# A change to a kernel

A Trainium2 kernel in Tile. Each change is traced through the code before it is run; then its result is given, and at the end why.

## The inputs

From the reference program:

~~~python
D_MODEL = 1024
BATCH = 1
SEQ = 256
DEPTH = 2
N_EVEN = (DEPTH + 1) // 2
N_ODD = DEPTH // 2
N_NORMS = 6
D_FF = ((8 * D_MODEL // 3 + 127) // 128) * 128
FFN_RES = 0.5
SB_HEADS = 8
SB_HEAD_DIM = 64
SB_WIDTH = SB_HEADS * SB_HEAD_DIM
SB_BLOCK = 128
CONV_CH = D_MODEL // 2
CONV_WIDTH = 31
EVEN_IN = 3 * SB_WIDTH + 2 * CONV_CH
EVEN_OUT = SB_WIDTH + CONV_CH
GLA_HEADS = 4
GLA_KEY = D_MODEL // 2
GLA_VAL = D_MODEL
GLA_DK = GLA_KEY // GLA_HEADS
GLA_DV = GLA_VAL // GLA_HEADS
GATE_RANK = 16
GATE_TAU = 16.0
GLA_CHUNK = 64
ODD_IN = 2 * GLA_KEY + 2 * GLA_VAL + GATE_RANK
NORM_EPS = 1e-6
DEPTH_2 = 1
N_HEADS_A = 8
HEAD_DIM_A = 64
ROT_DIM = HEAD_DIM_A // 4
ROPE_THETA = 500000.0
N_HEADS_IDX = 8
HEAD_DIM_IDX = 64
TOPK_MAX = 256
Q_BLOCK = 128
N_HEADS_R = 4
HEAD_DIM_RK = 128
HEAD_DIM_RV = 256
RET_CHUNK = 128
RET_THETA = 10000.0
D_FF_2 = 2816
NEG = -1e30
D_IN = sum(SPLIT_SIZES)
_drawn_inputs = setup_inputs
def setup_inputs(seed=0):
    out = dict(first_inputs(seed))
    for name, value in second_inputs(seed + 1).items():
        if name != "x":
            out[name + "_2"] = value
    return out
def setup_inputs(seed=0):
    import zlib
    import numpy as np
    out = dict(_drawn_inputs(seed))
    spreads = {}
    factors = {'conv_ln_b': 3.476,
     'gla_b_gate': 8.0,
     'b_ada_2': 8.0,
     'norm1_w_2': 8.0,
     'gn_w_2': 8.0,
     'norm2_w_2': 8.0,
     'final_norm_w_2': 2.85}
    for name, (base, spread) in spreads.items():
        noise = np.random.default_rng([zlib.crc32(name.encode()), seed]).standard_normal(out[name].shape)
        drawn = base * np.exp(spread * noise) if base else spread * noise
        out[name] = __import__('jax').numpy.asarray(drawn.astype(out[name].dtype))
    for name, factor in factors.items():
        out[name] = (out[name] * factor).astype(out[name].dtype)
    return out
~~~

## The kernel

This version passes the check below. Parts that the changes do not touch are left out, as marked.

~~~python
from contextlib import ExitStack
import numpy as np
import concourse.bass as bass
import concourse.tile as tile
from concourse import mybir
from concourse._compat import with_exitstack
F32 = mybir.dt.float32
F32R = mybir.dt.float32r
U8 = mybir.dt.uint8
AF = mybir.ActivationFunctionType
ALU = mybir.AluOpType
AX = mybir.AxisListType.X
S = 256
D = 1024
FF = 2816
NJ = FF // 256
EPS = 1e-6
NEG = -1e30
CW = 31
WCH = 1024
NRAW = 4
NS4 = 28
NS2 = 16
NH = 3
TB = (5, 6)
KO = (0, 4, 1, 5, 2, 6, 3, 7)
TD, TP, TC = (3, 2), 3, ((5, 6), (4, 6), (3, 6), (4, 6))
PRE = (1, 1, 2)
PRT = ((0, 0, 0), (1, 0, 0))
PRF = (0, 0, 2)
CT, CS = (2, 2), (0, 1)
CU = (0, 1, 2)
DEPTH = (14, (12, 9), (10, 10), (10, 10))
NT = 2
LO, CL = ((1, 0), (1, 1)), 1
SV = 3
NA = 3
LC = (1, 2, 1, 2, 2, 2, 2, 2)
NW = 8
KS = (1, 3, 5, 7)
TE = (2, 0, 4, 4)
HL = ((1, 1),)
W2 = dict(qa=0, ka=512, va=1024, iq=1536, ik=2048, iw=2112, qr=2120, kr=2632,
          vr=3144, gr=4168, ga=5192, gb=6216)
def constants():
# ... lines 46 to 81 left out
    c["c_rot"] = np.stack([np.tile(cos, (2, 1)), np.tile(sin, (2, 1))], 1)
    lg = np.log(np.float32(1.0) - np.float32(2.0) ** (-5.0 - np.arange(4, dtype=np.float32))).astype(np.float32)
# ... lines 84 to 92 left out
def weight_plan(a):
    plan = []
    def cols(name, w, c0, n, k0=0, nk=8):
        plan.append((name, w[k0 * 128:(k0 + nk) * 128, c0:c0 + n].rearrange("(k p) c -> p k c", p=128), nk, n))
    def tall(name, w, c0):
        for k0 in (0, 4):
            cols(name, w, c0, 256, k0, 4)
    def wide(name, w, c0=0, n=1024, nk=8):
        for cc in range(c0, c0 + n, 512):
            for k0 in range(0, nk, 2):
                cols(name, w, cc, 512, k0, 2)
    def tail(name, w):
        for k0 in range(0, 8, 2):
            for cc in (0, 512):
                cols(name, w, cc, 512, k0, 2)
    def ffn(wa, wb, b0, wo):
        for j in range(NJ + 1):
            if j == 0:
                for k0 in (0, 4):
                    cols("fa", wa, 0, 256, k0, 4)
                    cols("fb", wb, b0, 256, k0, 4)
            elif j < NJ:
                tall("fa", wa, j * 256)
                tall("fb", wb, b0 + j * 256)
            for i in range(2 if 0 < j <= NJ - NH else 2 * NH if j == NJ else 0):
                cols("fo", wo, 0, 1024, 2 * (min(j - 1, NJ - NH)) + i, 1)
# ... lines 119 to 163 left out
    def __init__(self, xh, xl):
        self.h, self.l = xh, xl
        self.r = None
        self.rb = None
@with_exitstack
def block_kernel(ctx: ExitStack, tc: tile.TileContext, a: dict, out: bass.AP, upto: int = 99):
    nc = tc.nc
    pe, act, dve, pool = nc.tensor, nc.scalar, nc.vector, nc.gpsimd
    const = ctx.enter_context(tc.tile_pool(name="const", bufs=1))
    raws = ctx.enter_context(tc.tile_pool(name="raws", bufs=NRAW))
    sm = ctx.enter_context(tc.tile_pool(name="sm", bufs=4))
    wk = ctx.enter_context(tc.tile_pool(name="wk", bufs=1))
    ps = ctx.enter_context(tc.tile_pool(name="ps", bufs=8, space=bass.MemoryType.PSUM))
    ctx.enter_context(tc.manual_schedule())
    def pb():
        return ps.tile([128, 512], F32, tag="pb", name="pb")
    def pp():
        return [pb(), pb()]
    def x8(shape, dt=F32R, name="x8"):
        return wk.tile(shape, dt, tag="x8", name=name, bufs=4)
    def s4(shape, dt=F32, name="s4"):
        return wk.tile(shape, dt, tag="s4", name=name, bufs=NS4)
    def s2(shape, dt=F32, name="s2"):
        return wk.tile(shape, dt, tag="s2", name=name, bufs=NS2)
# ... lines 188 to 191 left out
    def feed_dma(n):
        while pos["dma"] < min(n, len(plan)):
            i = pos["dma"]
            _, src, nk, n_ = plan[i]
            r = raws.tile([128, WCH], F32, tag="raw", name="raw")
            nc.sync.dma_start(r[:, :nk * n_].rearrange("p (k c) -> p k c", k=nk), src)
            raw_t[i] = r
            pos["dma"] += 1
    def feed_cv(n, lo_on=dve):
        while pos["cv"] < min(n, len(plan)):
# ... lines 202 to 218 left out
            pos["cv"] += 1
    def nxt(*names, ahead=True):
        i = pos["use"]
        for d_, nm in enumerate(names):
            assert plan[i + d_][0] == nm, (plan[i + d_][0], nm)
        n = i + len(names)
        feed_cv(max(n, min(i - 1 + pos["depth"], pos["cv"] + len(names) + 1)) if ahead else n)
        pos["use"] += len(names)
        for _ in names:
            for f in list(side):
                f()
        r = [cv_t.pop(i + d_) for d_ in range(len(names))]
        return r if len(r) > 1 else r[0]
    def catch_up(n, lo_on=dve):
        feed_cv(min(pos["use"] - 1 + pos["depth"], pos["cv"] + n), lo_on)
    def mm3(o, lh, ll, rh, rl, start, stop):
        pe.matmul(o, lh, rh, start=start, stop=False)
        pe.matmul(o, lh, rl, start=False, stop=False)
        pe.matmul(o, ll, rh, start=False, stop=stop)
    def tsl(t):
        return slice(t * 128, (t + 1) * 128)
    rows = const.tile([128, 3, 128], F32, name="rows")
    cols_ = const.tile([128, 3, 128], F32, name="cols")
    ident = const.tile([128, 128], F32, name="ident")
    ones = const.tile([128, 128], F32, name="ones")
    h = const.tile([128, 2, D], F32, name="h")
# ... lines 245 to 254 left out
    eps = const.tile([128, 1], F32, name="eps")
    dve.memset(eps, EPS)
    mhalf = const.tile([128, 4], F32, name="mhalf")
    dve.memset(mhalf, -0.5)
    def row_load(b, r0, src):
        pool.dma_start(rows[r0:r0 + src.shape[0], b, :], src)
    def col_load(b, n):
        p0 = pb()
        pe.transpose(p0[:, :n], rows[:n, b, :], ident[:n, :n])
        dve.tensor_copy(cols_[:, b, :n], p0[:, :n])
    def late_rows():
        row_load(2, 0, a["norm1_w_2"].rearrange("(k p) -> k p", p=128))
        row_load(2, 8, a["norm2_w_2"].rearrange("(k p) -> k p", p=128))
        row_load(2, 16, a["c_2"].rearrange("o (k p) -> (o k) p", p=128))
        row_load(2, 24, a["conv_dw_b"].rearrange("o (k p) -> (o k) p", p=128))
        row_load(2, 28, a["conv_ln_g"].rearrange("o (k p) -> (o k) p", p=128))
        row_load(2, 32, a["conv_ln_b"].rearrange("o (k p) -> (o k) p", p=128))
        row_load(2, 36, a["b_ada_2"].rearrange("(k p) -> k p", p=128))
        row_load(1, 0, a["conv_dw_w"][0].rearrange("w (k p) -> (w k) p", p=128))
    def gcol(l, n):
        c0 = (l * 6 + n) * 8
        return cols_[:, 0, c0:c0 + 8]
    def brow(src):
        t = s4([128, D], name="brow")
        pool.dma_start(t, bass.AP(tensor=src.tensor, offset=src.offset, ap=[[0, 128], [1, D]]))
        return t
    def rsqrt1(eng, ss, m, neps):
        v = sm.tile([128, 1], F32, tag="rs_v", name="rs_v")
        y = sm.tile([128, 1], F32, tag="rs_y", name="rs_y")
        eng.tensor_scalar(v, ss[:, 0:1], ss[:, 1:2], neps, op0=ALU.add, op1=ALU.add)
        eng.tensor_scalar(v, v, 4.0 ** -m, None, op0=ALU.mult)
        pool.tensor_tensor(y, v, mhalf[:, :1], op=ALU.pow)
        return y
    def rsqrtn(v, n):
        y = sm.tile([128, n], F32, tag="rn_y", name="rn_y")
        pool.tensor_tensor(y, v, mhalf[:, :n], op=ALU.pow)
        return y
    def sumsq1(ss, i, src, scale=1.0):
        sq = s2([128, 512], name="sq")
        act.activation(sq, src, AF.Square, scale=scale, accum_out=ss[:, i:i + 1])
    def sumsq(src2):
        ss = sm.tile([128, 2], F32, tag="ss", name="ss")
        for i in range(2):
            sumsq1(ss, i, src2[i])
        return ss
    def add_normed(t, f, gb, m, rin=None):
        tm = [s2([128, 512], name="tm") for _ in range(2)]
        def gain(i):
            g_ = gb[:, i * 512:(i + 1) * 512]
            if rin is None:
                dve.tensor_tensor(tm[i], f[i], g_, op=ALU.mult)
            else:
                dve.scalar_tensor_tensor(tm[i], in0=f[i], scalar=rin, in1=g_, op0=ALU.mult, op1=ALU.mult)
        def add(i):
            hv = h[:, t, i * 512:(i + 1) * 512]
            dve.scalar_tensor_tensor(hv, in0=tm[i], scalar=r, in1=hv, op0=ALU.mult, op1=ALU.add)
        ss = sm.tile([128, 2], F32, tag="ss", name="ss")
# ... lines 312 to 320 left out
    def add_gated(t, f, g):
        for i in range(2):
            hv = h[:, t, i * 512:(i + 1) * 512]
            tm = s2([128, 512], name="tm")
            dve.tensor_tensor(tm, f[i], g[:, i * 512:(i + 1) * 512], op=ALU.mult)
            dve.tensor_tensor(hv, hv, tm, op=ALU.add)
            if i == 0:
                yield
    def h_trans(nz, t, halves):
        if 0 in halves:
            nz.p = pp()
        for i in halves:
            for k in range(4):
                c0 = i * 512 + k * 128
                pe.transpose(nz.p[i][:, k * 128:(k + 1) * 128], h[:, t, c0:c0 + 128], ident)
    class Lazy:
        early = False
        def __init__(self, g):
            self.g = g
            self.x = Norm(x8([128, 8, S], name="xh"), x8([128, 8, S], name="xl"))
            self.x.r = [None, None]
        def trans(self, t, halves=(0, 1)):
            h_trans(self, t, halves)
        def spread(self, t=0):
            pass
        def evac(self, t):
            for k in KO:
                self.evac1(t, k)
        def evac1(self, t, k):
                x, sl = self.x, tsl(t)
                pk = self.p[k // 4][:, (k % 4) * 128:(k % 4 + 1) * 128]
                gk = self.g[:, k:k + 1]
                act.activation(x.h[:, k, sl], pk, AF.Copy, scale=gk)
                dve.scalar_tensor_tensor(x.l[:, k, sl], in0=pk, scalar=gk, in1=x.h[:, k, sl],
                                         op0=ALU.mult, op1=ALU.subtract)
        def scale(self, t):
            ss = sumsq([h[:, t, :512], h[:, t, 512:]])
            self.x.r[t] = rsqrt1(pool, ss, 5, D * EPS)
        def rows(self):
            p = pb()
            for t in range(2):
                pe.transpose(p[:, tsl(t)], self.x.r[t].to_broadcast([128, 128]), ident)
            self.x.rb = s2([128, S], name="rb")
            dve.tensor_copy(self.x.rb, p[:, :S])
    class Shifted:
        early = True
        def __init__(self, g, shift, fill):
            self.g, self.sh, self.fill = g, shift, fill
            self.x = Norm(x8([128, 8, S], name="xh"), x8([128, 8, S], name="xl"))
        def trans(self, t, halves=(0, 1)):
            h_trans(self, t, halves)
            if 1 not in halves:
                return
            self.r = rsqrt1(dve, sumsq([h[:, t, :512], h[:, t, 512:]]), 5, D * EPS)
            self.pg = [s2([128, 4, 128], name="pg") for _ in range(2)]
            for k in range(8):
                act.activation(self.pg[k // 4][:, k % 4], self.p[k // 4][:, (k % 4) * 128:(k % 4 + 1) * 128], AF.Copy,
                               scale=self.g[:, k:k + 1])
        def spread(self, t=0):
            if t:
                self.late = self.fill[1]()
            self.q = pb()
            pe.transpose(self.q[:, :128], self.r.to_broadcast([128, 128]), ident)
        def evac(self, t):
            x, sl = self.x, tsl(t)
            rb = self.q[:, None, :128]
            def scaled(k0, k1):
                v = self.pg[k0 // 4][:, k0 % 4:k0 % 4 + k1 - k0]
                dve.tensor_tensor(v, v, rb.to_broadcast([128, k1 - k0, 128]), op=ALU.mult)
# ... lines 390 to 399 left out
            (self.late if t else self.fill[0]())()
        def scale(self, t):
            pass
        def rows(self):
            pass
# ... lines 405 to 410 left out
        for _ in fin(0):
# ... lines 412 to 426 left out
        for _ in f1:
# ... lines 428 to 430 left out
    def rows_T(t, src, xh, xl, halves=(0, 1)):
        sl = tsl(t)
        p = {i: pb() for i in halves}
        for i in halves:
            for k in range(4):
                pe.transpose(p[i][:, k * 128:(k + 1) * 128], src[:, (4 * i + k) * 128:(4 * i + k + 1) * 128], ident)
        for i in halves:
            pk = p[i].rearrange("p (k c) -> p k c", k=4)
            act.activation(xh[:, 4 * i:4 * i + 4, sl], pk, AF.Copy)
            dve.tensor_tensor(xl[:, 4 * i:4 * i + 4, sl], pk, xh[:, 4 * i:4 * i + 4, sl], op=ALU.subtract)
    def split_sb(hi, lo, full):
        act.activation(hi, full, AF.Copy)
        dve.tensor_tensor(lo, full, hi, op=ALU.subtract)
    def wproj2(o, chs, x):
        for i in range(2):
            cs = slice(i * 128, (i + 1) * 128)
            for half in range(2):
                for k in range(4):
                    kk = 4 * half + k
                    mm3(o[:, i * S:(i + 1) * S], chs[half][0][:, k, cs], chs[half][1][:, k, cs],
                        x.h[:, kk], x.l[:, kk], kk == 0, kk == 7)
    def wp(name, x):
        p = pb()
        wproj2(p, nxt(name, name), x)
        return p
    def two(z):
        return z.rearrange("p (c s) -> p c s", c=2)
    def bc2(z):
        return z[:, None, :].to_broadcast([128, 2, S])
    def smm(o, t, ch, k0, nk, xh, xl):
        for k in range(ch[0].shape[1]):
            kk = k0 + k
            mm3(o, xh[:, kk, tsl(t)], xl[:, kk, tsl(t)], ch[0][:, k], ch[1][:, k], kk == 0, kk == nk - 1)
    def sproj(o, name, xh, xl, nk=8):
        for k0 in range(0, nk, 2):
            ch = nxt(name)
            for t in range(2):
                smm(o(t), t, ch, k0, nk, xh, xl)
    def sproj_ab(o, name, xh, xl, nk=8, mid=None):
        chs = nxt(*[name] * (nk // 2), ahead=mid is None)
        for t in range(2):
            for i, ch in enumerate(chs):
                if t == 0 and i == nk // 2 - 1 and mid:
                    mid.trans(1, [0])
                smm(o(t), t, ch, 2 * i, nk, xh, xl)
            if t == 0 and mid:
                mid.trans(1, [1])
                mid.evac(1)
                mid.scale(1)
                catch_up(CU[2])
# ... lines 481 to 485 left out
        def bank(t, n):
            f[t][n] = f[t][n] or pb()
            return f[t][n]
        def one(t, n, i):
            smm(bank(t, n), t, chs[i][n], 2 * i, 8, xh, xl)
# ... lines 491 to 509 left out
        def pieces():
            i0 = len(chs)
            cs = nxt(*[name] * (2 * (4 - i0)), ahead=False)
            for i in range(i0, 4):
                chs[i] = cs[2 * (i - i0):2 * (i - i0) + 2]
            return lambda t: [(lambda n=n, i=i: one(t, n, i)) for n in range(2) for i in todo[t][n]]
        return f, part, pieces
    mod = const.tile([128, 48], F32, name="mod")
    part = const.tile([128, 192], F32, name="part")
    sc = const.tile([128, 8], F32, name="sc")
    ada = {"i": 0, "acc": None}
    w_ada = a["w_ada_2"]
    NAD = 96
# ... lines 523 to 544 left out
    def ada_sum():
        if "fold" in ada:
            p = pb()
            pe.matmul(p[:, :192], ada.pop("fold"), part, start=True, stop=True)
            pv = p[:, :192].rearrange("p (c g) -> p c g", g=4)
            for g in range(4):
                ps_ = slice(32 * g, 32 * g + 32)
                dve.tensor_tensor(mod[ps_], pv[ps_, :, g], cols_[ps_, 2, 36:84], op=ALU.add)
    def gate_row(c0):
        g = s4([128, D], name="gate")
        def products(n):
            p = pb()
            for k in range(4):
                c = c0 + 4 * n + k
                pe.transpose(p[:, k * 128:(k + 1) * 128], mod[:, c:c + 1].to_broadcast([128, 128]), ident)
            return lambda: act.activation(g[:, n * 512:(n + 1) * 512], p, AF.Copy)
        return g, [lambda: products(0), lambda: products(1)]
# ... lines 562 to 564 left out
        def split_h(u):
            hh, hl = s2([128, 2, S], F32R, name="hh"), s2([128, 2, S], F32R, name="hl")
            split_sb(hh, hl, u)
            return hh, hl
# ... lines 569 to 598 left out
        def fpart(j, i, ch, t, n):
            hh, hl = hp[j]
            cs = slice(n * 512, (n + 1) * 512)
            mm3(f[t][n], hh[:, i, tsl(t)], hl[:, i, tsl(t)], ch[0][:, 0, cs], ch[1][:, 0, cs],
                j == 0 and i == 0, j == NJ - 1 and i == 1)
# ... lines 604 to 639 left out
        def pieces(t):
            def part(j, n):
                for i in range(2):
                    fpart(j, i, cho[2 * (j - NJ + NH) + i], t, n)
            return [(lambda j=j, n=n: part(j, n)) for n in range(2) for j in range(NJ - NH, NJ)]
        return f, pieces
    def even_mixer(nz):
# ... lines 647 to 703 left out
        def conv_some(n=None, m=TP):
            if n is None:
                n = TD[len(calls) % len(TD)]
                calls.append(n)
            for q, n_ in ((dq, n), (aq, m)):
                for _ in range(min(n_, len(q))):
                    tap(*q.pop(0))
# ... lines 711 to 731 left out
        qT, kT = s4([128, 4, S], name="qT"), s4([128, 4, S], name="kT")
        st = {}
        def qk(c, mid=()):
            p = wp("hq", x)
            for f in mid:
                f()
            dve.scalar_tensor_tensor(qT[:, 2 * c:2 * c + 2], in0=two(p), scalar=0.125, in1=bc2(x.rb),
                                     op0=ALU.mult, op1=ALU.mult)
            p = wp("hk", x)
            dve.tensor_tensor(kT[:, 2 * c:2 * c + 2], two(p), bc2(x.rb), op=ALU.mult)
        def logits(hp, pz, last):
            for i in range(2):
                pe.matmul(pz[i][:, :384], idr, zmask, start=True, stop=False)
            for c0, c1, s_ in ((0, 256, 0), (256, 384, 128)):
                for i in range(2):
                    o = 64 * i
                    pe.matmul(pz[i][:, c0:c1], kT[o:o + 64, hp, s_:s_ + 128], qT[o:o + 64, hp, s_:],
                              start=False, stop=last and c0 > 0)
        def z_(hp):
            pz = pp()
            logits(hp, pz, True)
            st[hp] = pz
        def e_(hp):
            pz = st[hp]
            e = s4([128, 2, 384], name="ze")
            for i in range(2):
                act.activation(e[:, i], pz[i][:, :384], AF.Abs)
            act.activation(e, e, AF.Exp, scale=-1.0)
            act.activation(e, e, AF.Ln, bias=1.0)
            conv_some(TE[hp], 0)
            for i in range(2):
                dve.scalar_tensor_tensor(e[:, i], in0=pz[i][:, :384], scalar=0.0, in1=e[:, i],
                                         op0=ALU.max, op1=ALU.add)
            st[hp] = pz, e
        def c_(hp):
            pz, e = st[hp]
            w = s4([128, 2, 384], name="zw")
            logits(hp, pz, False)
            for i in range(2):
                pe.matmul(pz[i][:, 0:256], ntri, e[:, i, 0:256], start=False, stop=False)
                pe.matmul(pz[i][:, 128:256], nones, e[:, i, 256:384], start=False, stop=False)
                pe.matmul(pz[i][:, 256:384], ntri, e[:, i, 256:384], start=False, stop=True)
            for i in range(2):
                act.activation(w[:, i], pz[i][:, :384], AF.Exp)
            st[hp] = w
        def o_(hp):
            w = st.pop(hp)
            po = pb()
            for i in range(2):
                o = 64 * i
                hs = slice((2 * hp + i) * 64, (2 * hp + i + 1) * 64)
                pe.matmul(po[o:o + 64, 0:256], v[:, 0, hs], w[:, i, :256], start=True, stop=False)
                pe.matmul(po[o:o + 64, 128:256], v[:, 1, hs], w[:, i, 256:], start=False, stop=True)
            act.activation(mh[:, hp], po[:, :S], AF.Copy)
            dve.tensor_tensor(ml[:, hp], po[:, :S], mh[:, hp], op=ALU.subtract)
        pm, pq = [], []
        def conv_mean():
            pm.append(pb())
            for c in range(4):
                pe.matmul(pm[0][:, :S], mean1, y[:, c], start=c == 0, stop=c == 3)
            for c in range(4):
                dve.tensor_tensor(y[:, c], y[:, c], pm[0][:, :S], op=ALU.subtract)
                act.activation(y2[:, c], y[:, c], AF.Square)
        def conv_var():
# ... lines 796 to 804 left out
            dve.scalar_tensor_tensor(t, in0=t, scalar=0.5, in1=rs, op0=ALU.mult, op1=ALU.mult)
            dve.scalar_tensor_tensor(rs, in0=t, scalar=1.5, in1=rs, op0=ALU.subtract, op1=ALU.mult, reverse0=True)
            for c in range(4):
                dve.tensor_tensor(y[:, c], y[:, c], rs, op=ALU.mult)
            for c in range(4):
                act.activation(y2[:, c], y[:, c], AF.Silu, scale=cols_[:, 2, 28 + c:29 + c],
                               bias=cols_[:, 2, 32 + c:33 + c])
                split_sb(mh[:, 4 + c], ml[:, 4 + c], y2[:, c])
        def z01():
            for hp in range(2):
                z_(hp)
                e_(hp)
# ... lines 817 to 832 left out
        conv_some(99, 99)
        part(HL, True)
        y2 = s4([128, 4, S], name="y2")
        c_(2)
# ... lines 837 to 843 left out
    def odd_mixer(nz):
        x = nz.x
        pos["depth"] = DEPTH[2][1]
        sc_ = s4([128, 2, 4, 128], name="scores")
        sx = s2([128, 4, 128], name="cross")
        v = [s4([128, D], name="v") for _ in range(2)]
        def evac_v(pv, n):
            for t in range(2):
                act.activation(v[t][:, n * 512:(n + 1) * 512], pv[t], AF.Copy, scale=x.r[t])
        pv = pp()
        sproj_ab(lambda t: pv[t], "gv", x.h, x.l, mid=nz)
        evac_v(pv, 0)
        sel = s2([128, 8, 128], U8, name="sel")
# ... lines 857 to 868 left out
        pool.memset(sc_, 0.0)
        pl = pb()
        ch = nxt("gl")
        for k in range(8):
            mm3(pl[:16, :S], ch[0][:, k], ch[1][:, k], x.h[:, k], x.l[:, k], k == 0, k == 7)
        act.preload_act_table_set("natural_log_exp_and_others")
        qT, kT = s4([128, 4, S], name="qT"), s4([128, 4, S], name="kT")
        def qk(c):
            p = wp("gq", x)
            if c == 0:
                nz.rows()
                dve.tensor_tensor(glr[:16], pl[:16, :S], x.rb[:16], op=ALU.mult)
            dve.scalar_tensor_tensor(qT[:, 2 * c:2 * c + 2], in0=two(p), scalar=128 ** -0.5, in1=bc2(x.rb),
                                     op0=ALU.mult, op1=ALU.mult)
            p = wp("gk", x)
            dve.tensor_tensor(kT[:, 2 * c:2 * c + 2], two(p), bc2(x.rb), op=ALU.mult)
        qk(0)
        lev = s2([128, 2, 256], F32R, name="lev")
        act.activation(lev, lr, AF.Copy)
        act.activation(sel, sf, AF.Copy)
        del lr, sf
        pu = pp()
        for t in range(2):
            pe.matmul(pu[t], glr[:17, tsl(t)], wg[:17], start=True, stop=True)
        ge = s4([128, 2, 512], name="ge")
        for t in range(2):
            act.activation(ge[:, t], pu[t], AF.Abs)
        act.activation(ge, ge, AF.Exp, scale=-1.0)
        act.activation(ge, ge, AF.Ln, bias=1.0)
        for t in range(2):
# ... lines 899 to 902 left out
        def keep_level(l, p):
            for t in range(2):
                dve.copy_predicated(sc_[:, t], sel[:, l:l + 1].to_broadcast([128, 4, 128]),
                                    p[t].rearrange("p (h c) -> p h c", h=4))
        cs, last = s4([128, 4, S], name="cs"), s4([128, 4, S], name="last")
        exs = {}
        def gate_sums():
            for t in range(2):
                p = pp()
                for hd in range(4):
                    o = p[hd // 2][:, (hd % 2) * 256:(hd % 2 + 1) * 256]
                    hs = slice(hd * 128, (hd + 1) * 128)
                    pe.matmul(o, gh[:, t, hs], lev[:, t], start=True, stop=False)
                    pe.matmul(o, gl[:, t, hs], lev[:, t], start=False, stop=True)
                for i in range(2):
                    pv = p[i].rearrange("p (h l c) -> p h l c", h=2, l=2)
                    act.activation(cs[:, 2 * i:2 * i + 2, tsl(t)], pv[:, :, 0], AF.Copy)
                    act.activation(last[:, 2 * i:2 * i + 2, tsl(t)], pv[:, :, 1], AF.Exp)
        def halves(z, n):
            z = z.rearrange("p h s -> p (h s)").rearrange("p (b u i) -> p b u i", u=2, i=n)
            return z[:, :, 0], z[:, :, 1]
        def with_qk(e, n, eng):
            (e0, e1), k0, q1 = halves(e, n), halves(kT, n)[0], halves(qT, n)[1]
            eng.tensor_tensor(e0, e0, k0, op=ALU.mult)
            eng.tensor_tensor(e1, e1, q1, op=ALU.mult)
        def decay(l):
# ... lines 929 to 931 left out
            ex = exs[l // 2][:, l % 2]
            (e0, e1), (c0, c1) = halves(ex, n), halves(cs, n)
            mid = c0[:, :, n - 1:n].to_broadcast([128, 512 // n, n])
            pool.tensor_tensor(e0, mid, c0, op=ALU.subtract)
            if l:
                pool.tensor_tensor(e1, c1, mid, op=ALU.subtract)
# ... lines 938 to 942 left out
        def level(l):
            p = pp()
            if l == 8:
                e = last
                for hd in range(4):
                    pe.matmul(p[0][:, hd * 128:(hd + 1) * 128], e[:, hd, :128], e[:, hd, 128:], start=True, stop=True)
                act.activation(sx.rearrange("p h c -> p (h c)"), p[0], AF.Copy)
                return
            e = exs[(l - 1) // 2][:, (l - 1) % 2] if l else None
            if l == 1:
                for t in range(2):
                    for hd in range(4):
                        c0 = t * 128
                        pe.matmul(p[0][0:64, (4 * t + hd) * 64:(4 * t + hd + 1) * 64], e[:, hd, c0:c0 + 64],
                                  e[:, hd, c0 + 64:c0 + 128], start=True, stop=True)
                act.activation(sc_[0:64, :, :, 64:128], p[0][0:64].rearrange("p (t h c) -> p t h c", t=2, h=4), AF.Copy)
                return
            for t in range(2):
                for hd in range(4):
                    o = p[t][:, hd * 128:(hd + 1) * 128]
                    if l == 0:
                        pe.matmul(o, kT[:, hd, tsl(t)], qT[:, hd, tsl(t)], start=True, stop=True)
                    else:
                        pe.matmul(o, e[:, hd, tsl(t)], e[:, hd, tsl(t)], start=True, stop=True)
            keep_level(l, p)
        sr = [s4([128, D], name="sr") for _ in range(2)]
        def evac_r(pv, n, *ts):
            for t in ts:
                act.activation(sr[t][:, n * 512:(n + 1) * 512], pv[t], AF.Silu, scale=x.r[t])
        def gain_r(n, *ts):
            for t in ts:
                rv = sr[t][:, n * 512:(n + 1) * 512].rearrange("p (h c) -> p h c", h=2)
                pool.tensor_tensor(rv, rv, gn[:, None, :].to_broadcast([128, 2, 256]), op=ALU.mult)
        gate_sums()
        level(0)
        steps = [lambda: decay(0), lambda: with_qk(last, 128, dve), lambda: decay(1), lambda: decay(2), lambda: level(1),
                 lambda: decay(3), lambda: level(8), lambda: level(2), lambda: level(3), lambda: decay(4),
                 lambda: level(4), lambda: decay(5), lambda: level(5), lambda: decay(6), lambda: level(6)]
        cuts = list(LC)
        def some_steps():
            for _ in range(cuts.pop(0) if cuts else 0):
                steps.pop(0)()
        side.append(some_steps)
        pv = pp()
        sproj(lambda t: pv[t], "gv", x.h, x.l)
        evac_v(pv, 1)
        pv = pp()
        sproj(lambda t: pv[t], "gr", x.h, x.l)
        evac_r(pv, 0, 0, 1)
        side.remove(some_steps)
# ... lines 993 to 995 left out
        oh, ol = x8([128, 8, S], name="oh"), x8([128, 8, S], name="ol")
        po = [pp(), pp()]
        def pov(t, hd):
            return po[t][hd // 2][:, (hd % 2) * 256:(hd % 2 + 1) * 256]
        rn, oy = [], [s4([128, D], name="oy") for _ in range(2)]
        for t in range(2):
            for hd in range(4):
                vs = slice(hd * 256, (hd + 1) * 256)
                if t:
                    pe.matmul(pov(t, hd), sx[:, hd], v[0][:, vs], start=True, stop=False)
                pe.matmul(pov(t, hd), sc_[:, t, hd], v[t][:, vs], start=not t, stop=True)
            ss = sm.tile([128, 4], F32, tag="ss4", name="ss4")
            for hd in range(4):
                sq = s2([128, 512], name="sq")
                act.activation(sq[:, :256], pov(t, hd), AF.Square, accum_out=ss[:, hd:hd + 1])
            v2 = sm.tile([128, 4], F32, tag="v4", name="v4")
            dve.tensor_scalar(v2, ss, 1.0 / 256, EPS, op0=ALU.mult, op1=ALU.add)
            rn.append(rsqrtn(v2, 4))
            if t == 0:
                gain_r(0, 0, 1)
        def gated(t, n):
            for hd in (2 * n, 2 * n + 1):
                vs = slice(hd * 256, (hd + 1) * 256)
                dve.scalar_tensor_tensor(oy[t][:, vs], in0=pov(t, hd), scalar=rn[t][:, hd:hd + 1], in1=sr[t][:, vs],
                                         op0=ALU.mult, op1=ALU.mult)
        pv1 = pp()
        chs = nxt(*["gr"] * 4)
        for t in range(2):
# ... lines 1024 to 1037 left out
    def second(nz):
# ... lines 1039 to 1043 left out
        for t in range(2):
            pv = pp()
            for i, ch in enumerate(chs):
                smm(pv[0], t, ch, 2 * i, 8, x.h, x.l)
# ... lines 1048 to 1066 left out
        nc.sync.dma_start(rope, a["c_rope"])
        nc.sync.dma_start(causal, a["c_causal"])
        nc.sync.dma_start(rot, a["c_rot"])
        turned = [s2([128, 2, S], name="turned") for _ in range(2)]
        for z in turned:
            pool.memset(z, 0.0)
        turns = []
        def rope_in(p):
            m, n = p.shape[0], p.shape[1]
            xs = s2([128, 2, S], name="xs")
            act.activation(xs[:m, :n], p, AF.Copy)
            pf = turned[len(turns) % 2]
            turns.append(1)
            for b in (0, 64):
                src = b if m == 128 else 0
                pool.dma_start(pf[b:b + 8, :n], xs[src + 8:src + 16, :n])
                pool.dma_start(pf[b + 8:b + 16, :n], xs[src:src + 8, :n])
            if m == 64:
                pool.dma_start(xs[64:128, :n], xs[0:64, :n])
            return xs, pf
        def roped(dst, xs):
            xs, pf = xs
            n = dst.shape[1]
            t1 = s2([128, 2, S], name="rt1")
            t2 = s2([128, 2, S], name="rt2")
            dve.tensor_tensor(t1[:, :n], xs[:, :n], rope[:, 0:1].to_broadcast([128, n, S]), op=ALU.mult)
            dve.tensor_tensor(t2[:, :n], pf[:, :n], rope[:, 1:2].to_broadcast([128, n, S]), op=ALU.mult)
            dve.tensor_tensor(dst, t1[:, :n], t2[:, :n], op=ALU.add)
        iqT, ikT, iws = s4([128, 4, S], name="iqT"), s2([128, S], name="ikT"), s2([128, 2, 8], name="iws")
        ch = nxt("ik")
        p = pp()
        for k in range(8):
            mm3(p[0][:72, :S], ch[0][:, k], ch[1][:, k], x.h[:, k], x.l[:, k], k == 0, k == 7)
        iwT = s2([128, S], name="iwT")
        dve.tensor_scalar(iwT[64:72], p[0][64:72, :S], float(np.float32(8 ** -0.5)), None, op0=ALU.mult)
        xk = rope_in(p[0][:64, None, :S])
        xq = rope_in(two(wp("iq", x)))
        for t in range(2):
            pe.transpose(p[1][:, t * 8:(t + 1) * 8], iwT[64:72, tsl(t)], ident[64:72, 64:72])
        dve.tensor_copy(iws, p[1][:, :16].rearrange("p (t h) -> p t h", t=2))
        xq1 = wp("iq", x)
        roped(ikT[:, None, :], xk)
        xq1 = rope_in(two(xq1))
        kb = s2([128, 2, S], name="kb")
        tasks = []
        def index_scores(t):
            n = (t + 1) * 128
            scr = s2([128, S], name="score")
            def scores(hq):
                p = pp()
                rl = s2([128, 2, S], name="relu")
                for i in range(2):
                    o = 64 * i
                    pe.matmul(p[i][:, :n], iqT[o:o + 64, hq, tsl(t)], ikT[o:o + 64, :n], start=True, stop=True)
                for i in range(2):
                    act.activation(rl[:, i, :n], p[i][:, :n], AF.Relu, scale=0.125)
                    w = iws[:, t, 2 * hq + i:2 * hq + i + 1]
                    if hq == 0 and i == 0:
                        dve.tensor_scalar(scr[:, :n], rl[:, i, :n], w, 0.0, op0=ALU.mult, op1=ALU.add)
                    else:
                        dve.scalar_tensor_tensor(scr[:, :n], in0=rl[:, i, :n], scalar=w, in1=scr[:, :n],
                                                 op0=ALU.mult, op1=ALU.add)
            def top8():
                m8 = sm.tile([128, 8], F32, tag="m8", name="m8")
                dve.max(out=m8, in_=scr[:, :n])
                dve.match_replace(out=scr[:, :n], in_to_replace=m8, in_values=scr[:, :n], imm_value=-3e38)
            def keep():
                dve.tensor_scalar(kb[:, t, :n], scr[:, :n], -2e38, NEG, op0=ALU.is_gt, op1=ALU.mult)
                dve.tensor_tensor(kb[:, t, n - 128:n], kb[:, t, n - 128:n], causal, op=ALU.min)
            def diag():
                dve.tensor_tensor(scr[:, n - 128:n], scr[:, n - 128:n], causal, op=ALU.add)
            return [(lambda hq=hq: scores(hq)) for hq in range(4)] + [diag] + [top8] * 8 + [keep]
        ta, tb = index_scores(0), index_scores(1)
        for i in range(len(ta)):
            tasks += [tb[i], ta[i]]
        def some_tasks(n=NT):
            for _ in range(min(n, len(tasks))):
                tasks.pop(0)()
        qk = {}
        for c in range(2):
            for nm_ in ("rq", "rk"):
                px = two(wp(nm_, x))
                if len(qk) == 0:
                    roped(iqT[:, 0:2], xq)
                elif len(qk) == 1:
                    roped(iqT[:, 2:4], xq1)
                    side.append(some_tasks)
                t1 = s2([128, 2, S], name="rt1")
                t2 = s2([128, 2, S], name="rt2")
                dve.tensor_tensor(t1, px, rot[:, 0:1].to_broadcast([128, 2, S]), op=ALU.mult)
                dve.tensor_tensor(t2, px, rot[:, 1:2].to_broadcast([128, 2, S]), op=ALU.mult)
                o = s2([128, 2, S], name=nm_)
                pool.tensor_tensor(o[:, 0], t1[:, 0], t2[:, 1], op=ALU.subtract)
                pool.tensor_tensor(o[:, 1], t2[:, 0], t1[:, 1], op=ALU.add)
                qk[nm_, c] = o
        for c in range(2):
            nc.sync.dma_start(dec[c], a["c_dec"][:, 2 * c:2 * c + 2])
        for n in range(2):
            if n:
                pv = pp()
                sproj(lambda t: pv[t], "rv", x.h, x.l)
                for t in range(2):
                    act.activation(vr[t][:, n * 512:(n + 1) * 512], pv[t], AF.Copy)
            rsc = dec[n]
            p = pp()
            q_, k_ = qk["rq", n], qk["rk", n]
            for c0, c1, sk, sq in ((0, 256, slice(0, 128), slice(0, 256)), (256, 384, slice(128, 256), slice(128, 256))):
                for u in range(2):
                    for i in range(2):
                        o = 64 * i
                        pe.matmul(p[i][:, c0:c1], k_[o:o + 64, u, sk], q_[o:o + 64, u, sq], start=u == 0, stop=u == 1)
            for i in range(2):
                dve.tensor_tensor(rsc[:, i], p[i][:, :384], rsc[:, i], op=ALU.mult)
        gw = brow(a["gn_w_2"])
        sg = [s4([128, D], name="sgr") for _ in range(2)]
        for n in range(2):
            pv = pp()
            sproj(lambda t: pv[t], "rg", x.h, x.l)
            for t in range(2):
                sv = sg[t][:, n * 512:(n + 1) * 512]
# ... lines 1187 to 1189 left out
        def ret_out(t):
            po = pp()
            for hd in range(4):
                o = po[hd // 2][:, (hd % 2) * 256:(hd % 2 + 1) * 256]
                vs = slice(hd * 256, (hd + 1) * 256)
                w = dec[hd // 2][:, hd % 2]
                if t:
                    pe.matmul(o, w[:, 128:256], vr[0][:, vs], start=True, stop=False)
                    pe.matmul(o, w[:, 256:384], vr[1][:, vs], start=False, stop=True)
                else:
                    pe.matmul(o, w[:, 0:128], vr[0][:, vs], start=True, stop=True)
            pov = [po[hd // 2][:, (hd % 2) * 256:(hd % 2 + 1) * 256] for hd in range(4)]
            bs = sm.tile([128, 4, 6], F32, tag="bs", name="bs")
            mv = sm.tile([128, 4, 2], F32, tag="mv", name="mv")
            for hd in range(4):
                dve.bn_stats(bs[:, hd], pov[hd])
            for hd in range(4):
                dve.bn_aggr(mv[:, hd], bs[:, hd])
            v4 = sm.tile([128, 4], F32, tag="v4", name="v4")
            dve.tensor_scalar(v4, mv[:, :, 1], EPS, None, op0=ALU.add)
            r = rsqrtn(v4, 4)
            nmr = sm.tile([128, 4], F32, tag="nmr", name="nmr")
            dve.scalar_tensor_tensor(nmr, in0=mv[:, :, 0], scalar=-1.0, in1=r, op0=ALU.mult, op1=ALU.mult)
            oy = s4([128, D], name="oy")
            for hd in range(4):
                vs = slice(hd * 256, (hd + 1) * 256)
                act.activation(oy[:, vs], pov[hd], AF.Identity, scale=r[:, hd:hd + 1], bias=nmr[:, hd:hd + 1])
            dve.tensor_tensor(oy, oy, sg[t], op=ALU.mult)
            return oy
        qT, kT = s4([128, 4, S], name="qT"), s4([128, 4, S], name="kT")
        oy = []
        for c in range(2):
            p = wp("qa", x)
            if c:
                roped(qT[:, 0:2], xq)
            xq = rope_in(two(p))
            oy.append(ret_out(c))
            p = wp("ka", x)
            if c:
                roped(kT[:, 0:2], xk)
            xk = rope_in(two(p))
        side.remove(some_tasks)
        some_tasks(99)
        mh, ml = s4([128, 4, S], F32R, name="mh"), s4([128, 4, S], F32R, name="ml")
        lgs = {}
        def logits(hq, t):
            n = (t + 1) * 128
            p = pp()
            for i in range(2):
                o = 64 * i
                pe.matmul(p[i][:, :n], qT[o:o + 64, hq, tsl(t)], kT[o:o + 64, hq, :n], start=True, stop=True)
            lg = s2([128, 2, S], name="logit")
            for i in range(2):
                dve.scalar_tensor_tensor(lg[:, i, :n], in0=p[i][:, :n], scalar=0.125, in1=kb[:, t, :n],
                                         op0=ALU.mult, op1=ALU.add)
            nm = sm.tile([128, 2], F32, tag="nm", name="nm")
            dve.tensor_reduce(nm, lg[:, :, :n], axis=AX, op=ALU.max, negate=True)
            lgs[hq, t] = lg, nm
        def probs(hq, t):
            n = (t + 1) * 128
            lg, nm = lgs[hq, t]
            su = sm.tile([128, 2], F32, tag="su", name="su")
            for i in range(2):
                act.activation(lg[:, i, :n], lg[:, i, :n], AF.Exp, bias=nm[:, i:i + 1], accum_out=su[:, i:i + 1])
            ri = sm.tile([128, 2], F32, tag="ri", name="ri")
            dve.reciprocal(ri, su)
            for i in range(2):
                pool.tensor_scalar(lg[:, i, :n], lg[:, i, :n], ri[:, i:i + 1], None, op0=ALU.mult)
        pts = {}
        def probs_T(hq, t):
            n = (t + 1) * 128
            lg, _ = lgs.pop((hq, t))
            if t == 0:
                pts[hq] = s4([128, 2, 384], name="pT")
            w = pts[hq]
            pt = two(pb())
            for i in range(2):
                for b in range(t + 1):
                    pe.transpose(pt[:, i, b * 128:(b + 1) * 128], lg[:, i, b * 128:(b + 1) * 128], ident)
            if t == 0:
                act.activation(w[:, :, :128], pt[:, :, :128], AF.Copy)
            else:
                act.activation(w[:, :, 128:], pt[:, :, :n], AF.Copy)
        def att_out(hq):
            w = pts.pop(hq)
            po = pb()
            for i in range(2):
                o = 64 * i
                hs = slice((2 * hq + i) * 64, (2 * hq + i + 1) * 64)
                pe.matmul(po[o:o + 64, 0:256], va[:, 0, hs], w[:, i, 0:256], start=True, stop=False)
                pe.matmul(po[o:o + 64, 128:256], va[:, 1, hs], w[:, i, 256:384], start=False, stop=True)
            act.activation(mh[:, hq], po[:, :S], AF.Copy)
            dve.tensor_tensor(ml[:, hq], po[:, :S], mh[:, hq], op=ALU.subtract)
        att = [[]]
        att.append([lambda: rows_T(0, oy[0], oh, ol), lambda: roped(qT[:, 2:4], xq)])
        att.append([lambda: rows_T(1, oy[1], oh, ol), lambda: roped(kT[:, 2:4], xk)])
        for u in range(11):
            att.append([(probs_T, u - 2), (logits, u)])
            att.append([(probs, u)] + ([(att_out, u - 3)] if u % 2 else []))
        def some_att(n=1):
            for _ in range(min(n, len(att))):
                for f in att.pop(0):
                    if not isinstance(f, tuple):
                        f()
                    elif 0 <= f[1] < 8:
                        f[0](f[1] // 2, *([f[1] % 2] if f[0] is not att_out else []))
        gbt = [s4([128, D], name="gb") for _ in range(2)]
        def gates(dst, name, n):
            pv = pp()
            sproj(lambda t: pv[t], name, x.h, x.l)
            for t in range(2):
                act.activation(dst[t][:, n * 512:(n + 1) * 512], pv[t], AF.Sigmoid)
# ... lines 1302 to 1304 left out
        for n in range(2):
            pv = pp()
            sproj(lambda t: pv[t], "rp", oh, ol)
            for t in range(2):
                gv = gbt[t][:, n * 512:(n + 1) * 512]
# ... lines 1310 to 1314 left out
        some_att(99)
        f = [pp(), pp()]
        sproj(lambda t: f[t][0], "ap", mh, ml, nk=4)
        chs = nxt("ap", "ap")
        xh3, xl3 = x8([128, 8, S], name="wh"), x8([128, 8, S], name="wl")
        for t in range(2):
            for i in range(2):
                smm(f[t][1], t, chs[i], 2 * i, 4, mh, ml)
            for n in range(2):
                gv = ga[t][:, n * 512:(n + 1) * 512]
                dve.tensor_tensor(gv, f[t][n], gv, op=ALU.mult)
                dve.tensor_tensor(gv, gv, gbt[t][:, n * 512:(n + 1) * 512], op=ALU.add)
        for t in range(2):
            rows_T(t, ga[t], xh3, xl3)
        f, _, pieces = sproj_tail("wo", xh3, xl3)
        return f, pieces()
    def dump():
        for t in range(2):
            nc.sync.dma_start(out[0, t * 128:(t + 1) * 128, :], h[:, t])
    def sc_init():
        act.activation(sc, cols_[:, 2, 16:24], AF.Silu)
    started = []
    def each():
        started.append(1)
        if len(started) == 1:
            late_rows()
            return
        if len(started) == 2:
            col_load(1, 124)
            col_load(2, 84)
            sc_init()
        for _ in range(NA):
            ada_step()
    nz = Lazy(gcol(0, 0))
    warm = pb()
    for _ in range(NW):
        pe.matmul(warm[:, :128], ones, ones, start=True, stop=True)
    col_load(0, 96)
    nz.trans(0)
# ... lines 1354 to 1365 left out
    pos["cv"] = 4
    nz.scale(0)
    for i in range(6):
        l, s = divmod(i, 3)
# ... lines 1370 to 1379 left out
        else:
            assert ada["i"] == NAD
            A1 = const.tile([128, 8], F32, name="A1")
            dve.scalar_tensor_tensor(A1, in0=mod[:, 8:16], scalar=1.0, in1=cols_[:, 2, 0:8], op0=ALU.add, op1=ALU.mult)
            g1, fill = gate_row(16)
            nz = Shifted(A1, mod[:, 0:8], fill)
        boundary(pieces, lambda t: add_normed(t, f[t], gb, 5 if s == 1 else 4, rin[t]), nz, PRT[l] if s == 1 else PRF)
        if upto == i:
            dump()
# ... lines 1389 to 1391 left out
    A2 = const.tile([128, 8], F32, name="A2")
    dve.scalar_tensor_tensor(A2, in0=mod[:, 32:40], scalar=1.0, in1=cols_[:, 2, 8:16], op0=ALU.add, op1=ALU.mult)
    g2, fill = gate_row(40)
    nz = Shifted(A2, mod[:, 24:32], fill)
    boundary(pieces, lambda t: add_gated(t, f[t], g1), nz, PRE)
    if upto == 6:
        dump()
# ... lines 1399 to 1401 left out
    for t in range(2):
        for q in pieces(t):
            q()
        for _ in add_gated(t, f[t], g2):
# ... lines 1406 to 1410 left out
        r = rsqrt1(dve, ss, 5, D * EPS)
        act.activation(y[1], y[1], AF.Copy, scale=r)
        dve.tensor_scalar(y[0], y[0], r, None, op0=ALU.mult)
        for i, eng in enumerate((nc.sync, act)):
            eng.dma_start(out[0, t * 128:(t + 1) * 128, i * 512:(i + 1) * 512], y[i])
    assert pos["use"] == len(plan)
_INS = ['x', 'norm_g', 'ffn1_w_in', 'ffn1_w_out', 'ffn2_w_in', 'ffn2_w_out', 'hyb_w_in', 'hyb_w_out', 'conv_dw_w',
# ... lines 1418 to 1420 left out
def kernel(**inputs):
# ... lines 1422 to 1427 left out
    for name, v in given.items():
        arrays[f"in_{name}_dram"] = v
        args[name] = nc.dram_tensor(f"in_{name}_dram", v.shape, mybir.dt.from_np(v.dtype), kind="ExternalInput").ap()
    o = nc.dram_tensor("out_0_dram", (1, S, D), F32, kind="ExternalOutput").ap()
# ... lines 1432 to 1436 left out
~~~

## The check

Each version is built for the chip and then run in the instruction-level simulator with its race detector on. The run must end, and the outputs must be finite and agree with the reference within bounds. A version can fail by a data race, a semaphore race, a deadlock, NaN or inf, wrong values, a read of memory that it has not written, or a refusal by the build. The simulator fills memory that was never written with NaN and refuses most reads of bytes that still belong to an earlier tile. Tile gives a tile its slot at its first write; tiles of one tag take their slots in the order in which the code first writes them, while other ready work may be reordered; a deadlock over slots is found when the kernel is built. The race detector takes semaphore waits and drains, with what follows from them, as order. Queue order serves between TensorE's matmuls and transposes, except in the row-tile case below; on another engine it does not order a compute instruction's write after an earlier compute instruction's read, whatever the distance. It also counts as data races, when nothing orders them, two engines on one PSUM bank and 32-partition quadrant, reads included; two matmuls from different row tiles of one tiling mode into one bank and quadrant; and two Pool instructions in which different Q7 cores both read or both write the same 16 partitions, the cores being counted from each operand's start partition. A wait on an engine's compute instruction covers its earlier compute instructions. Most reads of SBUF or PSUM bytes last written under another tensor's name are refused, padding included.

## Change 1, to the kernel above

~~~diff
--- before.py
+++ after.py
@@ -1109,23 +1109,27 @@
         xq1 = rope_in(two(xq1))
         kb = s2([128, 2, S], name="kb")
         tasks = []
-        def index_scores(t):
-            n = (t + 1) * 128
-            scr = s2([128, S], name="score")
-            def scores(hq):
-                p = pp()
-                rl = s2([128, 2, S], name="relu")
+        scr_ = [s2([128, S], name="score") for _ in range(2)]
+        def scores(hq):
+            p = pp()
+            rl = s4([128, 2, 384], name="relu")
+            for t, c0 in ((1, 0), (0, 256)):
+                n = (t + 1) * 128
                 for i in range(2):
                     o = 64 * i
-                    pe.matmul(p[i][:, :n], iqT[o:o + 64, hq, tsl(t)], ikT[o:o + 64, :n], start=True, stop=True)
-                for i in range(2):
-                    act.activation(rl[:, i, :n], p[i][:, :n], AF.Relu, scale=0.125)
+                    pe.matmul(p[i][:, c0:c0 + n], iqT[o:o + 64, hq, tsl(t)], ikT[o:o + 64, :n], start=True, stop=True)
+            for i in range(2):
+                act.activation(rl[:, i], p[i][:, :384], AF.Relu, scale=0.125)
+                for t, c0 in ((1, 0), (0, 256)):
+                    n = (t + 1) * 128
+                    scr, z = scr_[t], rl[:, i, c0:c0 + n]
                     w = iws[:, t, 2 * hq + i:2 * hq + i + 1]
                     if hq == 0 and i == 0:
-                        dve.tensor_scalar(scr[:, :n], rl[:, i, :n], w, 0.0, op0=ALU.mult, op1=ALU.add)
+                        dve.tensor_scalar(scr[:, :n], z, w, 0.0, op0=ALU.mult, op1=ALU.add)
                     else:
-                        dve.scalar_tensor_tensor(scr[:, :n], in0=rl[:, i, :n], scalar=w, in1=scr[:, :n],
-                                                 op0=ALU.mult, op1=ALU.add)
+                        dve.scalar_tensor_tensor(scr[:, :n], in0=z, scalar=w, in1=scr[:, :n], op0=ALU.mult, op1=ALU.add)
+        def index_scores(t):
+            n, scr = (t + 1) * 128, scr_[t]
             def top8():
                 m8 = sm.tile([128, 8], F32, tag="m8", name="m8")
                 dve.max(out=m8, in_=scr[:, :n])
@@ -1135,8 +1139,10 @@
                 dve.tensor_tensor(kb[:, t, n - 128:n], kb[:, t, n - 128:n], causal, op=ALU.min)
             def diag():
                 dve.tensor_tensor(scr[:, n - 128:n], scr[:, n - 128:n], causal, op=ALU.add)
-            return [(lambda hq=hq: scores(hq)) for hq in range(4)] + [diag] + [top8] * 8 + [keep]
+            return [diag] + [top8] * 8 + [keep]
         ta, tb = index_scores(0), index_scores(1)
+        for hq in range(4):
+            tasks += [lambda hq=hq: scores(hq), lambda: None]
         for i in range(len(ta)):
             tasks += [tb[i], ta[i]]
         def some_tasks(n=NT):
~~~

### Trace

1. The diff, hunk by hunk.
- Hunk 1: `scores(hq)` moves out of `index_scores` and serves both query blocks. `scr_` is two `s2` tiles [128, 256] created up front. `rl` moves from tag `s2` ([128, 2, 256]) to tag `s4` ([128, 2, 384]). One `pp()` pair (tag `pb`) takes four matmuls: block t=1 at columns 0:256, block t=0 at 256:384. One Relu per bank covers `[:, :384]`. The VectorE folds read slices of `rl` and write `scr_[t]`.
- Hunk 2: `index_scores` returns only `diag`, eight `top8`, `keep`. The task list starts with four `scores(hq)`, each followed by an empty lambda.

2. Shapes and indices of the matmuls. For t=1: n=256, c0=0, output `p[i][:, 0:256]`, stationary `iqT[o:o+64, hq, 128:256]`, moving `ikT[o:o+64, :256]`. For t=0: n=128, c0=256, output `p[i][:, 256:384]`, stationary `iqT[o:o+64, hq, 0:128]`, moving `ikT[o:o+64, :128]`. The last column, 384, lies inside the 512 of `pb()`. Operands are SBUF fp32, both starting at partition o = 0 or 64, the output in PSUM at partition 0. Queries land on the output partitions, keys on the columns, as before.

3. Does the second `start=True` in a bank spoil the first result? Order on TensorE for one hq: A = (t=1, i=0) into `p[0][:, 0:256]`, B = (t=1, i=1) into `p[1][:, 0:256]`, C = (t=0, i=0) into `p[0][:, 256:384]`, D = (t=0, i=1) into `p[1][:, 256:384]`. The Trainium skill, page "PSUM — Partial Sum Buffer", states that a first matmul clears the written-bits of the whole bank but leaves the data, which stays readable by ScalarE. The page warns about two open groups in a bank, where a later matmul without the flag overwrites. Each of A to D carries `start=True, stop=True`, so no later matmul adds onto columns 0:256. C clears bits only; A's values survive for the Relu.

4. Do two row tiles meet in one bank? A and C both use o = 0 and both write `p[0]`. B and D both use o = 64 and both write `p[1]`. The index `i` picks the bank and the row tile together: `o = 64 * i` with `p[i]`. So each bank sees a single row tile, and queue order serves between A and C, and between B and D. `p[0]` and `p[1]` are two live tiles of `ps`, each 2 KiB per partition, one bank apiece. Neighbouring weight matmuls write other `pb` tiles; a reused slot is granted only after the release of the old tile, which follows its Relu.

5. ScalarE against TensorE on the bank. `act.activation(rl[:, i], p[i][:, :384], AF.Relu, scale=0.125)` is traced after all four matmuls and reads the bytes of both writers of `p[i]`, so it carries a read-after-write dependency on A and C (or B and D). All 384 columns over 128 partitions are written: 0:256 and 256:384. No VectorE instruction touches `p` here, so no second reader shares the bank. Columns 384:512 are never read.

6. The `rl` tile. Size 2 × 384 × 4 = 3072 bytes per partition. Tag `s4` holds [128, D] fp32 tiles of 4096 bytes, so the slot size does not change and the pool total stays as it was. `rl[:, i]` has shape [128, 384], matching the input. The first write is the Relu; the reads `rl[:, i, 0:256]` and `rl[:, i, 256:384]` follow it under the same name and within its range.

7. The folds into `scr_`. For hq=0, i=0: t=1 writes `scr_[1][:, :256]` with `tensor_scalar`, weight `iws[:, 1, 0:1]`; t=0 writes `scr_[0][:, :128]`, weight `iws[:, 0, 0:1]`. For hq=0, i=1 both take the accumulating branch with head 1. Middle trip hq=2, i=1: head 5. Last trip hq=3, i=1: head 7, the last of the eight columns of `iws`. Per block the heads are summed 0 to 7, the same order as the old code, so the scores are bit-equal and the top-64 selection is unchanged. `scr_[0][:, 128:256]` is never written; `diag`, `top8` and `keep` for t=0 all slice `:n` with n=128 (`diag` uses 0:128). Consecutive folds now alternate between `scr_[1]` and `scr_[0]`; each in-place fold reads what an earlier VectorE fold wrote, a dependency on the same tile that Tile tracks and guards with a wait. All inputs and the pointer scalar start at partition 0 in SBUF.

8. Task list and timing. Old count: 14 per block, 28 in all. New count: 8 + 2 × 10 = 28. With NT = 2, call k (k = 0..3) of `some_tasks` pops `scores(k)` and the empty lambda; before, it popped `scores(k)` for t=1 and t=0. Call 4 pops both `diag`, calls 5 to 12 the `top8` pairs, call 13 both `keep`. Every stage falls at the same call as before. Is `iqT[:, 2:4]` written before hq=2 reads it? `side.append(some_tasks)` comes directly after `roped(iqT[:, 2:4], xq1)`, and `roped(ikT[:, None, :], xk)` and the copy into `iws` come earlier still. The lambda binds `hq=hq`, which closes the late-binding question; the name `scores` resolves to the new function in `second`.

9. First-write order in tag `s2`. `scr_[0]` is created first, `scr_[1]` written first. The slot comes at the first write, so creation order does not count. Write order stays block 1 then block 0. Eight `rl` tiles leave tag `s2`, which eases its 16 slots.

10. Can tag `s4` run out? `wp` calls `nxt(name, name)`, which runs `side` twice, so calls 0 and 1 fall in `wp("rq", x)` of c=1 and calls 2 and 3 in `wp("rk", x)` of c=1. Each takes one `s4` slot. Its release needs the Relu and four folds, which depend on `iqT`, `ikT`, `iws`, a `pb` pair and the `scr_` slots, all produced earlier in program order. So one free slot out of 28 is enough for progress. Printed `s4` tiles live then: `iqT`, `g1`, the `g2` row, possibly `vr`, far below 28. The allocation of the converted weight chunks is in `feed_cv`, left out, and some tiles of `second` are left out, so the live count cannot be formed. Printed lines show a higher demand later (`gw`, `sg` × 2, `qT`, `kT`, `oy` × 2, `mh`, `ml`, `pT`, `gb` × 2, with `pT` taken inside side work), by which time all four `rl` tiles can be released. The ring phase of later `s4` tiles shifts by four allocations, harmless with a free pool.

11. PSUM slots. Each call now takes two banks instead of four. In `wp`, `p = pb()` is created before `nxt` but first written after the side work, so it holds no slot meanwhile. Pressure on the eight banks falls; each pair is held for two matmuls per bank and one Relu.

12. Weighing. No fault is certain. The riskiest new access is the second `start=True` matmul into a bank that already holds the t=1 scores, closed by `start=True, stop=True` on every matmul and by `o = 64 * i` paired with `p[i]`. The residual risk is a slot deadlock in tag `s4` from the extra live `rl`, which depends on lines left out and is not shown by the printed ones. The forecast is a pass.

Verdict before the run: it passes the check (chance of passing: 88 in 100).

### Result

The version passed the check. It also gave the right result on a Trainium2 chip.

## Why change 1 passed

A near version failed with a data race:

~~~text
PsumBankConflict: PSUM bank conflict (core 0): PE WRITE(pb_11435) and the earlier PE WRITE(pb_11435) both use PSUM bank 5, partitions 0-31, and nothing orders them: the earlier instruction is PE instruction #6999 and engine PE is only synchronized with PE instructions through #6902. PSUM collision: two Tensor Engine matmuls from different row tiles (stationary operands at SBUF partitions 0 and 64, tiling mode 64x128) write the same PSUM bank quadrant (partitions 0-127 and 0-127) without ordering. The PE array runs different row tiles of one tiling mode concurrently; on trn2 this is NRT error 1004 (PSUM_COLLISION) at 4 or more fp32 columns per matmul and silently wrong sums at 1-2 columns.
[cut]
~~~

From that version to this one (the hunks that bear on the fault; one other is left out):

~~~diff
--- before.py
+++ after.py
@@ -1110,21 +1110,25 @@
         kb = s2([128, 2, S], name="kb")
         tasks = []
-        def index_scores(t):
-            n = (t + 1) * 128
-            scr = s2([128, S], name="score")
-            def scores(hq):
-                p = two(pb())
-                rl = s2([128, 2, S], name="relu")
+        scr_ = [s2([128, S], name="score") for _ in range(2)]
+        def scores(hq):
+            p = pp()
+            rl = s4([128, 2, 384], name="relu")
+            for t, c0 in ((1, 0), (0, 256)):
+                n = (t + 1) * 128
                 for i in range(2):
                     o = 64 * i
-                    pe.matmul(p[:, i, :n], iqT[o:o + 64, hq, tsl(t)], ikT[o:o + 64, :n], start=True, stop=True)
-                act.activation(rl[:, :, :n], p[:, :, :n], AF.Relu, scale=0.125)
-                for i in range(2):
+                    pe.matmul(p[i][:, c0:c0 + n], iqT[o:o + 64, hq, tsl(t)], ikT[o:o + 64, :n], start=True, stop=True)
+            for i in range(2):
+                act.activation(rl[:, i], p[i][:, :384], AF.Relu, scale=0.125)
+                for t, c0 in ((1, 0), (0, 256)):
+                    n = (t + 1) * 128
+                    scr, z = scr_[t], rl[:, i, c0:c0 + n]
                     w = iws[:, t, 2 * hq + i:2 * hq + i + 1]
                     if hq == 0 and i == 0:
-                        dve.tensor_scalar(scr[:, :n], rl[:, i, :n], w, 0.0, op0=ALU.mult, op1=ALU.add)
+                        dve.tensor_scalar(scr[:, :n], z, w, 0.0, op0=ALU.mult, op1=ALU.add)
                     else:
-                        dve.scalar_tensor_tensor(scr[:, :n], in0=rl[:, i, :n], scalar=w, in1=scr[:, :n],
-                                                 op0=ALU.mult, op1=ALU.add)
+                        dve.scalar_tensor_tensor(scr[:, :n], in0=z, scalar=w, in1=scr[:, :n], op0=ALU.mult, op1=ALU.add)
+        def index_scores(t):
+            n, scr = (t + 1) * 128, scr_[t]
             def top8():
                 m8 = sm.tile([128, 8], F32, tag="m8", name="m8")
@@ -1235,11 +1241,12 @@
         def logits(hq, t):
             n = (t + 1) * 128
-            p = two(pb())
+            p = pp()
             for i in range(2):
                 o = 64 * i
-                pe.matmul(p[:, i, :n], qT[o:o + 64, hq, tsl(t)], kT[o:o + 64, hq, :n], start=True, stop=True)
+                pe.matmul(p[i][:, :n], qT[o:o + 64, hq, tsl(t)], kT[o:o + 64, hq, :n], start=True, stop=True)
             lg = s2([128, 2, S], name="logit")
-            dve.scalar_tensor_tensor(lg[:, :, :n], in0=p[:, :, :n], scalar=0.125,
-                                     in1=kb[:, t:t + 1, :n].to_broadcast([128, 2, n]), op0=ALU.mult, op1=ALU.add)
+            for i in range(2):
+                dve.scalar_tensor_tensor(lg[:, i, :n], in0=p[i][:, :n], scalar=0.125, in1=kb[:, t, :n],
+                                         op0=ALU.mult, op1=ALU.add)
             nm = sm.tile([128, 2], F32, tag="nm", name="nm")
             dve.tensor_reduce(nm, lg[:, :, :n], axis=AX, op=ALU.max, negate=True)
~~~

The change packs two score blocks into each PSUM bank, so the likeliest break was two TensorE writes from different row tiles in one bank. The heads of a pair have K = 64, with stationary operands at partitions `o = 64 * i`, that is 0 and 64. The passing code shares a bank along `t` and splits banks along `i`: `p = pp()` with `pe.matmul(p[i][:, c0:c0 + n], iqT[o:o + 64, hq, tsl(t)], ...)`. Each bank sees one row tile, at columns 0:256 and 256:384, and queue order suffices.

The near version had `p = two(pb())` with output `p[:, i, :n]`, which puts both row tiles into one tile and one bank. Its message names exactly that: two PE writes to `pb_11435` in bank 5, stationary operands at partitions 0 and 64, tiling mode 64x128, unordered. The same pattern stood in its `scores` and its `logits`; the message does not name the function, and `scores` is likely since it is traced first.

The rule comes from the message and agrees with the Trainium skill, page "PSUM — Partial Sum Buffer": different row tiles may not write one bank at the same time. The same page covers the second `start=True`: it clears bits, not data, and nothing accumulates afterwards.

The trace in hindsight. Step 4 decided it: `i` selects both the row tile and the bank. Steps 3 and 5 closed the shared-bank questions correctly.

Step 11 is right in "Each call now takes two banks instead of four": `nxt` runs `side` twice per `wp`, and each `some_tasks` call formerly popped two `scores`, four banks, so that count holds; no number fails on recount (28 tasks, 3072 bytes, eight `rl` tiles leaving `s2`). Step 10 is false in listing "the `g2` row" among the live `s4` tiles: `g2, fill = gate_row(40)` stands after the loop, next to the `boundary` that adds the mixer's `f` with `g1`, so that row is not yet created while the scores run. Its conclusion does not depend on it.

Step 10 rested on left-out lines (`feed_cv`, tiles of `second`) and guessed the live `s4` count; the successful build settles that doubt, with no slot deadlock.

To carry over. When several K = 64 matmuls are packed into one PSUM bank, check that the index choosing the stationary operand's start partition also chooses the bank. Column ranges of a bank may be shared by matmuls of one row tile when each starts and stops its own group.
